# GELU-gated multiply: in-place GELU on two fixed input tiles, swapped DMA queues, and a new set of declared non-dependencies

A Trainium2 kernel in Tile, reviewed for correctness before it was run.

## The reference

~~~python
import numpy as np
from scipy.special import erf
def setup_inputs():
    batch, seq, dim = (32, 512, 2048)
    return {'x': np.random.randn(batch, seq, dim).astype(np.float32)}
def reference(x: np.ndarray) -> np.ndarray:
    half_dim = x.shape[-1] // 2
    x1, x2 = (x[..., :half_dim].copy(), x[..., half_dim:].copy())
    gelu_x1 = 0.5 * x1 * (1 + erf(x1 / np.sqrt(2)))
    return (gelu_x1 * x2).astype(np.float32)
import numpy as _np_drawn
_drawn = setup_inputs
def setup_inputs():
    _np_drawn.random.seed(182683824)
    return _drawn()
~~~

## The kernel before

This version passed the check below.

~~~python
from contextlib import ExitStack
import concourse.bass as bass
import concourse.tile as tile
from concourse import bass_utils, mybir
from concourse._compat import with_exitstack
GELU = mybir.ActivationFunctionType.Gelu
@with_exitstack
def kernel_body(
    ctx: ExitStack,
    tc: tile.TileContext,
    x: bass.AP,
    out: bass.AP,
):
    nc = tc.nc
    P = nc.NUM_PARTITIONS
    x_flat = x.flatten_outer_dims()
    out_flat = out.flatten_outer_dims()
    n_rows, dim = x_flat.shape
    half = dim // 2
    R = 8
    x_t = x_flat.rearrange("(n p r) d -> n p r d", p=P, r=R)
    o_t = out_flat.rearrange("(n p r) d -> n p r d", p=P, r=R)
    n_tiles = x_t.shape[0]
    xpool = ctx.enter_context(tc.tile_pool(name="xpool", bufs=2))
    opool = ctx.enter_context(tc.tile_pool(name="opool", bufs=1))
    o_tiles = [opool.tile([P, R, half], out.dtype, name=f"o{k}_tile") for k in range(2)]
    def load(i):
        x_tile = xpool.tile([P, R, dim], x.dtype, name="x_tile")
        for rows in (slice(0, 4), slice(4, 8)) if i == 0 else (slice(0, 8),):
            dma = nc.sync.dma_start(out=x_tile[:, rows, :], in_=x_t[i][:, rows, :])
            before_gelu[i % 2].append(dma.ins)
        return x_tile
    def store(queue, i, o_tile, rows):
        dma = queue.dma_start(out=o_t[i][:, rows, :], in_=o_tile[:, rows, :])
        before_gelu[i % 2].append(dma.ins)
    before_gelu = [], []
    ahead = [load(0), load(1)]
    for i in range(n_tiles):
        x_tile = ahead.pop(0)
        o_tile = o_tiles[i % 2]
        last = i == n_tiles - 1
        pieces = i == 0 or last
        steps = ((0, 2), (2, 4), (4, 8)) if pieces else ((0, 5), (5, 8))
        muls = []
        for lo, hi in steps:
            rows = slice(lo, hi)
            tc.keep_in_program_order(
                nc.scalar.activation(
                    out=o_tile[:, rows, :], in_=x_tile[:, rows, :half], func=GELU
                )
            )
            mul = nc.vector.tensor_mul(
                out=o_tile[:, rows, :],
                in0=o_tile[:, rows, :],
                in1=x_tile[:, rows, half:],
            )
            for ins in before_gelu[i % 2]:
                tc.declare_no_dep(mul.ins, ins, reason="ScalarE waited for it")
            muls.append(mul.ins)
            if pieces and hi % 4 == 0:
                store(nc.sync if last else nc.scalar, i, o_tile, slice(hi - 4, hi))
        before_gelu[i % 2].extend(muls)
        if not pieces:
            store(nc.sync if i == n_tiles - 2 else nc.scalar, i, o_tile, slice(0, R))
        if i + 2 < n_tiles:
            ahead.append(load(i + 2))
_INS = ['x']
_OUTS = [((32, 512, 1024), 'float32')]
def kernel(**inputs):
    import numpy as _np
    import concourse.bacc as _bacc
    import concourse.tile as _tile
    from concourse import mybir as _mybir
    from concourse.bass_utils import run_bass_kernel_spmd as _run
    nc = _bacc.Bacc("TRN2", target_bir_lowering=False, num_devices=1)
    arrays, args = {}, []
    for name in _INS:
        a = _np.ascontiguousarray(inputs[name])
        if a.dtype.kind in "iu":
            a = a.astype(_np.int64)
        arrays[f"in_{name}_dram"] = a
        args.append(nc.dram_tensor(f"in_{name}_dram", a.shape, _mybir.dt.from_np(a.dtype), kind="ExternalInput").ap())
    for i, (shape, dtype) in enumerate(_OUTS):
        dt = _mybir.dt.from_np(_np.dtype(dtype))
        args.append(nc.dram_tensor(f"out_{i}_dram", shape, dt, kind="ExternalOutput").ap())
    with _tile.TileContext(nc) as tc:
        kernel_body(tc, *args)
    r = _run(nc, [arrays], core_ids=[0])
    got = tuple(r.results[0][f"out_{i}_dram"] for i in range(len(_OUTS)))
    return got[0]
~~~

## The change

The kernel streams sixteen tiles of 1024 rows, applies GELU to the first half of each row and multiplies by the second half. The change keeps two fixed input tiles and writes the GELU back over the input, so the GELU no longer waits directly for the store of an earlier output tile. Loads move to the ScalarE queue and stores to the sync queue. Dependencies that another wait already covers are declared away, so that each instruction keeps only the waits it needs.

~~~diff
--- before.py
+++ after.py
@@ -20,51 +20,56 @@
     R = 8
     x_t = x_flat.rearrange("(n p r) d -> n p r d", p=P, r=R)
     o_t = out_flat.rearrange("(n p r) d -> n p r d", p=P, r=R)
     n_tiles = x_t.shape[0]
-    xpool = ctx.enter_context(tc.tile_pool(name="xpool", bufs=2))
+    xpool = ctx.enter_context(tc.tile_pool(name="xpool", bufs=1))
     opool = ctx.enter_context(tc.tile_pool(name="opool", bufs=1))
+    x_tiles = [xpool.tile([P, R, dim], x.dtype, name=f"x{k}_tile") for k in range(2)]
     o_tiles = [opool.tile([P, R, half], out.dtype, name=f"o{k}_tile") for k in range(2)]
+    def no_wait(ins, others):
+        for other in others:
+            tc.declare_no_dep(ins, other, reason="implied by another wait")
+    x_users, o_users = ([], []), ([], [])
+    loads = {}
     def load(i):
-        x_tile = xpool.tile([P, R, dim], x.dtype, name="x_tile")
+        x_tile = x_tiles[i % 2]
+        loads[i] = []
         for rows in (slice(0, 4), slice(4, 8)) if i == 0 else (slice(0, 8),):
-            dma = nc.sync.dma_start(out=x_tile[:, rows, :], in_=x_t[i][:, rows, :])
-            before_gelu[i % 2].append(dma.ins)
-        return x_tile
-    def store(queue, i, o_tile, rows):
-        dma = queue.dma_start(out=o_t[i][:, rows, :], in_=o_tile[:, rows, :])
-        before_gelu[i % 2].append(dma.ins)
-    before_gelu = [], []
-    ahead = [load(0), load(1)]
+            dma = nc.scalar.dma_start(out=x_tile[:, rows, :], in_=x_t[i][:, rows, :])
+            loads[i].append(dma.ins)
+    load(0)
+    load(1)
     for i in range(n_tiles):
-        x_tile = ahead.pop(0)
-        o_tile = o_tiles[i % 2]
+        x_tile, o_tile = x_tiles[i % 2], o_tiles[i % 2]
         last = i == n_tiles - 1
         pieces = i == 0 or last
         steps = ((0, 2), (2, 4), (4, 8)) if pieces else ((0, 5), (5, 8))
-        muls = []
+        gelus, muls = [], []
         for lo, hi in steps:
             rows = slice(lo, hi)
-            tc.keep_in_program_order(
+            gelu = tc.keep_in_program_order(
                 nc.scalar.activation(
-                    out=o_tile[:, rows, :], in_=x_tile[:, rows, :half], func=GELU
+                    out=x_tile[:, rows, :half], in_=x_tile[:, rows, :half], func=GELU
                 )
             )
+            no_wait(gelu.ins, x_users[i % 2])
             mul = nc.vector.tensor_mul(
                 out=o_tile[:, rows, :],
-                in0=o_tile[:, rows, :],
+                in0=x_tile[:, rows, :half],
                 in1=x_tile[:, rows, half:],
             )
-            for ins in before_gelu[i % 2]:
-                tc.declare_no_dep(mul.ins, ins, reason="ScalarE waited for it")
+            no_wait(mul.ins, loads[i] + x_users[i % 2] + o_users[i % 2])
+            gelus.append(gelu.ins)
             muls.append(mul.ins)
             if pieces and hi % 4 == 0:
-                store(nc.sync if last else nc.scalar, i, o_tile, slice(hi - 4, hi))
-        before_gelu[i % 2].extend(muls)
+                part = slice(hi - 4, hi)
+                nc.sync.dma_start(out=o_t[i][:, part, :], in_=o_tile[:, part, :])
         if not pieces:
-            store(nc.sync if i == n_tiles - 2 else nc.scalar, i, o_tile, slice(0, R))
+            nc.sync.dma_start(out=o_t[i], in_=o_tile)
+        x_users[i % 2].extend(gelus + muls + loads[i])
+        o_users[i % 2].extend(muls)
         if i + 2 < n_tiles:
-            ahead.append(load(i + 2))
+            load(i + 2)
 _INS = ['x']
 _OUTS = [((32, 512, 1024), 'float32')]
 def kernel(**inputs):
     import numpy as _np
~~~

## The check

The check is the build for the chip, then a run in the instruction-level simulator with its race detector on. The run must end, and the outputs must be finite and agree with the reference within bounds. The ways it can end:

A. it passes
B. a data race: two accesses to the same memory (SBUF, PSUM or DRAM) that nothing orders, a PSUM bank conflict among them
C. a semaphore race: a wait that different increments can meet, or an increment or clear that is not ordered with a wait and can change what the wait sees
D. deadlock or hang: instructions wait on each other for ever, whether the build finds the cycle, the simulator stops, or the run times out
E. NaN or inf turns up in an output or on the way
F. wrong values: finite, but they differ from the reference by more than the check allows
G. a read of memory that was never written or still holds another tile's data, or an access out of bounds
H. the build refuses the kernel: no space, an operand or instruction that the hardware rules do not allow, or a check of the builder such as low-precision accumulation
I. the chip stops the program with an error

## The review, before the run

The most dangerous code is the set of dropped dependencies, so each one needs a remaining chain that implies it.

**x tiles, tile i in buffer i % 2.** The writers are `load(i)` and the GELUs; the readers are the GELUs and the multiplies.
- `load(i)` is traced at the end of trip i-2, and no dependency is removed from it. It therefore waits for the GELUs, multiplies and load of trip i-2.
- `no_wait(gelu.ins, x_users[i % 2])` drops only users from trips i-2 and earlier, because `x_users` is extended after the steps of a trip. `loads[i]` is not yet in that list, so GELU i still waits for load i, which follows everything dropped.
- The multiply drops `loads[i]`. Its `in0` is what the GELU of the same rows wrote, and that GELU is not in any dropped list. That GELU waited for the load, or follows an earlier GELU on ScalarE that did.
- Tile 0 is loaded in pieces 0:4 and 4:8. Steps (0,2) and (2,4) lie in the first piece and (4,8) in the second, so no step straddles pieces.
- GELU in place reads and writes the same elements. Steps cover disjoint rows, so a later GELU does not touch rows that an earlier multiply is reading.

**o tiles.** The writers are the multiplies; the readers are the stores.
- `o_users` holds multiplies only. Stores are in no list, so multiply i keeps its wait for store i-2, which itself waited for multiply i-2. The dropped write-after-write is implied.
- At i = 2, step (0,5) overlaps both stores of tile 0 and waits for both; step (5,8) overlaps the second.
- At i = 15, `hi % 4 == 0` holds at 4 and 8, giving stores 0:4 and 4:8. Every row is stored once. Middle trips store the whole tile.

**Deadlock.** Load i+2 waits for multiply i, which waits for GELU i and store i-2. Each is earlier in program order, so the graph has no cycle. ScalarE's queue now carries loads as well as GELUs, but the VectorE work that a stalled load waits on has its GELUs ahead of that load. The tiles are fixed with one slot per name, so slots are never recycled.

**Semaphores.** There are 17 loads and 18 stores. When load i+2 issues, only load i+1 and stores i-1 and i can be outstanding. When the store of a middle trip i issues, of the transfers before it in code order only store i-1 and load i+1 can be outstanding. With eight hardware DMA semaphores used in rotation, the transfer eight places back is already ordered before the new one. Even load 5 against the first store of tile 0 is covered: it waits for multiply 3, which follows multiply 2 on VectorE, and that one waited for the store.

**Space and shapes.** The x tiles take 2 × 64 KiB and the o tiles 2 × 32 KiB, 192 KiB per partition as before. The Trainium skill's "SBUF — State Buffer" page gives about 208 KiB usable. `o_t[i]` and `o_tile` are both [128, 8, 1024]. Loads from ScalarE and stores from sync are both plain fp32 hardware-DGE copies, so no cast is involved.

**Uninitialised reads.** Every x row is loaded before its GELU, and every o row is written before its store.

**Numerics.** GELU, multiply and fp32 dtypes are unchanged; only the intermediate's location moved.

**Least trust.** Two builder usages are new. `gelu = tc.keep_in_program_order(...)` needs the call to return the instruction, where the old code ignored the result. `in_=o_tile` passes the tile unsliced. Neither is settled by the code shown; both look like ordinary uses, and a failure in either would stop the build. Among the dependencies, the multiply's dropped `loads[i]` deserves the closest look, and it holds because each GELU covers exactly the multiply's rows.

Chances: A 0.88, B 0.03, C 0.02, D 0.02, E 0.005, F 0.01, G 0.01, H 0.02, I 0.005.

Forecast: A.

## The result

The version passed the check. It also gave the right result on a Trainium2 chip.

## Why

The run passed with the race detector on, and the chip gave the right result. What follows explains that from the code. No run above drops or restores a single declaration, so each hypothetical change below is not run.

**Output tiles: the wait on the store moved to VectorE.** In the version before, ScalarE wrote `o_tile` first, so the multiply could drop its waits on loads and stores. Now the multiply is the first writer of `o_tile`. The new call is `no_wait(mul.ins, loads[i] + x_users[i % 2] + o_users[i % 2])`, and `o_users[i % 2].extend(muls)` puts only multiplies in that list. The wait of multiply i on store i-2 therefore stays. That store waited for the multiplies of trip i-2 on its rows, so dropping those multiplies loses nothing. Had the old habit survived, with stores collected into the dropped list, nothing in the shown code would hold VectorE back from overwriting a tile that a store was still reading.

The differing step widths also fit. In trip 2 the step (0, 5) overlaps both stores of tile 0, rows 0:4 and 4:8, and keeps a wait on each. The step (5, 8) overlaps the second.

**Input tiles: the load carries the reuse.** `no_wait` is called only on `gelu.ins` and `mul.ins`, never on a load. `load(i + 2)` keeps its waits on everything trip i did to that buffer. A GELU may then drop `x_users[i % 2]`, because it still waits for its own load, which followed those users.

This rests on the position of `x_users[i % 2].extend(gelus + muls + loads[i])`, after the step loop. If it stood before the steps, it would put `loads[i]` into the GELU's dropped list, and the GELU could read the buffer before the load landed.

**The multiply's dropped load.** `in1=x_tile[:, rows, half:]` reads bytes that only the load wrote, and the direct edge is gone. `in0=x_tile[:, rows, :half]` keeps the edge to the GELU of the same rows, which is in no dropped list. That GELU depends on the load that brought both halves of those rows. For tile 0 the loads split at row 4, and the steps (0, 2), (2, 4), (4, 8) never cross row 4. A step of (0, 5) on tile 0 would still hold, since its GELU would wait for both pieces. On tile 0, a multiply that reached rows of a load piece which no GELU before it had read would break it.

**In-place GELU.** Input and output are the same view, element for element, in fp32. Steps have disjoint rows, so a later GELU does not touch what an earlier multiply reads. The arithmetic is unchanged.

**No cycle.** In code order, the GELUs and multiplies of trip i come before the store of their rows, and `load(i + 2)` comes last; on tiles 0 and 15 the first store stands between the steps. The load waits for the multiplies of trip i; those wait for GELU i and store i-2. Every wait points backwards. Moving loads to `nc.scalar` puts their waits in the ScalarE stream, but the GELUs they indirectly need stand before them.

**Space.** Two tiles of 64 KiB and two of 32 KiB make 192 KiB per partition, as before, and the build accepted it.

**Not settled.** How the builder assigns semaphores to the 17 loads and 18 stores is not printed. Neither is the inside of `declare_no_dep` and `keep_in_program_order`. Which declarations actually removed a wait is unknown, and no timing is given.

## On a chip

A simulator pass leaves open whether the chip behaves as the simulator assumes. Here the chip also gave the right result, which answers this for the runs made; that timing never exposes an order the code lacks rests on the pass with the race detector on and on the chains read from the code.

## The review in hindsight

The forecast was right. The step that decided it was "`o_users` holds multiplies only. Stores are in no list, so multiply i keeps its wait for store i-2". That is where the new design differs most from the old one, whose list held loads, stores and multiplies together. The check of `loads[i]` through the GELU of the same rows was equally needed and sound.

The two builder usages it left open, the returned value of `keep_in_program_order` and the unsliced `o_tile`, are settled by the build: both were accepted.

One real weakness is the semaphore paragraph. "With eight hardware DMA semaphores used in rotation" assumes an assignment that nothing shown states. The count for load 5 is correct under that assumption: in code order it comes eight transfers after the first store of tile 0. The pass agrees with the conclusion without proving the premise.

## What to carry to other kernels

When a change declares dependencies away, name for each dropped edge the kept chain that implies it, and check that the chain covers the same rows. When the first writer of a buffer moves to another engine, the wait on the buffer's previous reader must move with it or be implied by another kept chain, so look at what the dropped lists contain and at what point of the trip they are extended. Here the lists were extended after the steps and held no stores, the loads dropped nothing, and each multiply read rows that its own GELU had written; the chains above rest on all of these.
